# A change to a kernel

A Trainium2 kernel in raw Bass. Each change is traced through the code before it is run; then its result is given, and at the end why.

## The inputs

From the reference program:

~~~python
D_MODEL = 1024
BATCH = 1
SEQ = 256
DEPTH = 2
D_FF = 2816
N_EVEN = (DEPTH + 1) // 2
N_ODD = DEPTH // 2
N_ADA = 9
EPS = 1e-6
NEG_INF = -1e30
Q_BLOCK = 128
CONV_WIDTH = 512
CONV_GROUPS = 8
CONV_TAPS = 3
MLA_HEADS = 8
MLA_NOPE = 64
MLA_ROPE = 32
MLA_V = 64
Q_LORA = 256
KV_LORA = 128
ROPE_THETA = 10000.0
HY_IN = 3 * CONV_WIDTH + Q_LORA + KV_LORA + MLA_ROPE
HY_MIX = CONV_WIDTH + MLA_HEADS * MLA_V
NSA_HEADS = 16
NSA_KV_HEADS = 2
NSA_GROUP = NSA_HEADS // NSA_KV_HEADS
NSA_DK = 64
CMP_BLOCK = 32
CMP_STRIDE = 16
CMP_HID = 128
SLC_BLOCK = 64
N_SEL = 8
WINDOW = 512
FORCE_SCORE = 1e4
NSA_KV_W = 2 * NSA_KV_HEADS * NSA_DK
NSA_IN = NSA_HEADS * NSA_DK + 3 * NSA_KV_W + 3 * NSA_HEADS
N_MIXERS = 2
CONV_WIDTH_2 = 31
N_HEADS = 8
HEAD_DIM = 64
QK_WIDTH = N_HEADS * 2 * HEAD_DIM
V_WIDTH = N_HEADS * 2 * HEAD_DIM
RMS_EPS = 1e-6
SUBLN_EPS = 1e-5
LN_EPS = 1e-5
N_CONV_LAYERS = (DEPTH + 1) // 2
N_ATTN_LAYERS = DEPTH // 2
_drawn_inputs = setup_inputs
def setup_inputs(seed=0):
    out = dict(first_inputs(seed))
    for name, value in second_inputs(seed + 1).items():
        if name != "x":
            out[name + "_2"] = value
    return out
def setup_inputs(seed=0):
    import zlib
    import numpy as np
    out = dict(_drawn_inputs(seed))
    spreads = {}
    factors = {'norm_g': 3.615,
     'hy_q_norm': 8.0,
     'hy_kv_norm': 8.0,
     'nsa_cmp_pe': 21.264,
     'nsa_gate_b': 23.262,
     'attn_lambda_q1_2': 6.694,
     'attn_lambda_q2_2': 3.944,
     'conv_b_pw1_2': 2.667,
     'conv_ln_b_2': 2.809}
    for name, (base, spread) in spreads.items():
        noise = np.random.default_rng([zlib.crc32(name.encode()), seed]).standard_normal(out[name].shape)
        drawn = base * np.exp(spread * noise) if base else spread * noise
        out[name] = __import__('jax').numpy.asarray(drawn.astype(out[name].dtype))
    for name, factor in factors.items():
        out[name] = (out[name] * factor).astype(out[name].dtype)
    return out
~~~

## The kernel

This version passes the check below. Parts that the changes do not touch are left out, as marked.

~~~python
import math
from contextlib import ExitStack
from itertools import groupby
import numpy as np
import concourse.bass as bass
from concourse import mybir
F32 = mybir.dt.float32
F32R = mybir.dt.float32r
BF16 = mybir.dt.bfloat16
I32 = mybir.dt.int32
ALU = mybir.AluOpType
ACT = mybir.ActivationFunctionType
AXX = mybir.AxisListType.X
P = 128
T = 256
TT = T // P
D = 1024
KD = D // P
FF = 2816
STEP = 2 * P
NSTEP = FF // STEP
# ... lines 22 to 36 left out
    at = 0
# ... lines 38 to 49 left out
NCMP = (T - 32) // 16 + 1
# ... lines 51 to 66 left out
    def take(self, name, n=1):
        v = self.get(name, 0)
        self[name] = v + n
        return v
def program(nc, x_in, pos_in, vec_in, con_in, ada_in, stream_in, out):
    ctx = ExitStack()
    with ctx:
        def sb(name, shape, dt=F32):
            return ctx.enter_context(nc.sbuf_tensor(name, shape, dt))
        def ps(name, shape):
            return ctx.enter_context(nc.psum_tensor(name, shape, F32))
        def sem(name):
            return ctx.enter_context(nc.semaphore(name))
# ... lines 80 to 85 left out
        hf = sb("hf", [P, KD, T])
        h_hi = sb("h_hi", [P, KD, T], F32R)
        h_lo = sb("h_lo", [P, KD, T], F32R)
        silu = sb("silu", [P, 2 * T])
        gf = sb("gf", [P, 2 * T])
        g_hi = sb("g_hi", [P, 2 * T], F32R)
        g_lo = sb("g_lo", [P, 2 * T], F32R)
        z_hi = sb("z_hi", [P, 2 * T], F32R)
# ... lines 94 to 96 left out
        var = sb("var", [P, 8])
# ... lines 98 to 103 left out
        eps_ = sb("eps", [P, 2])
        ident = sb("ident", [P, P])
# ... lines 106 to 113 left out
        small = sb("small", [P, 208])
        hid = sb("hid", [P, 2 * NCMP])
        hid4 = sb("hid4", [P, 2, 4 * NCMP])
        qT = sb("qT", [P, KD, T])
        kT = sb("kT", [P, KD, T])
        vt = sb("vt", [P, TT, D])
        ot = sb("ot", [P, TT, D])
        pr = sb("pr", [P, 3, 2 * T])
        pT = sb("pT", [P, 2, 2 * T])
        nmax = sb("nmax", [P, 4, 4])
        sums = sb("sums", [P, 3, 8])
# ... lines 125 to 130 stand in the diff
        N = ps("N", [P, 512])
        x_loaded = sem("x_loaded")
# ... lines 133 to 154 left out
        hh_ready = sem("hh_ready")
        h_ready = sem("h_ready")
# ... lines 157 to 167 left out
        read_act = sem("read_act")
        read_dve = sem("read_dve")
# ... lines 170 to 177 left out
        p_ready = sem("p_ready")
        t_ready = sem("t_ready")
        pt_ready = sem("pt_ready")
        pv_done = sem("pv_done")
        o_read = sem("o_read")
        sqrt_ready = sem("sqrt_ready")
        yg_ready = sem("yg_ready")
# ... lines 185 to 190 stand in the diff
        blk_ready = sem("blk_ready")
        cmp_hi = sem("cmp_hi")
        cmp_in = sem("cmp_in")
# ... lines 194 to 199 stand in the diff
        dw_done = sem("dw_done")
# ... lines 201 to 206 left out
        def v(name, i=0, n=1, rows=slice(None)):
            at = VEC[name][0] + i
            return vec[rows, at:at + n]
# ... lines 210 to 212 left out
        def mm3(out_, w_hi, w_lo, r_hi, r_lo, start, stop, **kw):
            nc.tensor.matmul(out_, w_hi, r_hi, start=start, stop=False, **kw)
            nc.tensor.matmul(out_, w_hi, r_lo, start=False, stop=False, **kw)
            return nc.tensor.matmul(out_, w_lo, r_hi, start=False, stop=stop, **kw)
# ... lines 217 to 245 left out
        def ada_chunks(buf):
# ... lines 247 to 249 left out
            return [t[:, 2 * k:2 * k + 2, :].rearrange("p a b -> p (a b)") for t in
# ... lines 251 to 258 stand in the diff
            return Y[:, 2 * b:2 * b + 2, :].rearrange("p k t -> p (k t)") if b < 2 else AB[:, 0, :]
        def turn_bank(G):
            return Y[:, 4 + 2 * (G % 2):6 + 2 * (G % 2), :].rearrange("p k t -> p (k t)")
        def out_bank(bt):
            return M if bt % 2 == 0 else N
# ... lines 264 to 266 left out
        cos_, sin_ = ot[:, 1, 512:768], ot[:, 1, 768:1024]
# ... lines 268 to 275 stand in the diff
            gs = []
# ... lines 277 to 312 left out
        def diff_groups():
            gs = []
            for pair in range(4):
                for t in range(TT):
                    for h in (2 * pair, 2 * pair + 1):
                        gs.append(dict(
# ... lines 319 to 327 stand in the diff
        DEFERRED = (6, 8, 9, 11)
# ... lines 329 to 331 left out
        def y_bank(b):
            return Y[:, 2 * b:2 * b + 2, :].rearrange("p k t -> p (k t)")
# ... lines 334 to 351 left out
            def next_slab():
                j = c.take("slab")
                load(j % 3, j, j // 3)
# ... lines 355 to 418 left out
        def _(pe):
            c = Count()
            def slab():
                j = c.take("slab")
                pe.wait_ge(lo_done[j % 3], j // 3 + 1)
                return hi[j % 3], lo[j % 3], used[j % 3]
# ... lines 425 to 578 left out
            def result(*readers):
                o = c.take("res")
                old = c.setdefault("hist", [])
                if o >= 2:
                    for s_, n_ in old[o - 2]:
                        pe.wait_ge(s_, n_)
                old.append([r if isinstance(r, tuple) else (READERS[r], c.take("read_" + r) + 1) for r in readers])
                return AB[:, o % 2, :]
            def halves(bank):
                return [bank[:, 0:T], bank[:, T:2 * T]]
            def all_read():
                pe.wait_ge(read_act, c["read_a"])
                pe.wait_ge(read_dve, c["read_d"])
# ... lines 592 to 601 left out
            def tokens(outs, n):
                w_hi, w_lo, done = slab()
                for t in range(TT):
                    for k in range(KD):
                        mm = mm3(outs[t], h_hi[:, k, t * P:(t + 1) * P], h_lo[:, k, t * P:(t + 1) * P],
                                 w_hi[:, k * 2 * P:k * 2 * P + n], w_lo[:, k * 2 * P:k * 2 * P + n],
                                 k == 0, k == KD - 1)
                return mm.then_inc(done, 1)
# ... lines 610 to 623 left out
            def attention(groups, lead, beside=None):
                g0 = c.take("grp", len(groups))
                b0 = c.take("batch", groups[-1]["batch"] + 1)
                def scores(g):
# ... lines 628 to 644 left out
                    for u, (q_ap, k_ap, bias) in enumerate(gr["units"]):
                        out_ = score_bank(g, lead)[:, u * gr["room"]:u * gr["room"] + gr["nk"]]
                        nc.tensor.matmul(out_, q_ap, k_ap, start=True, stop=not bias)
                        for i, (b_at, l_ap, r_ap) in enumerate(bias):
                            mm = nc.tensor.matmul(out_[:, b_at:b_at + r_ap.shape[-1]], l_ap, r_ap, start=False,
                                                  stop=(i == len(bias) - 1))
# ... lines 651 to 657 stand in the diff
                        w = gr["heads"] * gr["room"]
# ... lines 659 to 665 stand in the diff
                                                     ident[:, :])
                            n += 1
                    mm.then_inc(t_ready, 1)
                def values(g):
                    G, gr = g0 + g, groups[g]
                    pe.wait_ge(pt_ready, G + 1)
                    if "values" in gr:
                        done, count = values_read[gr["values"]]
                        pe.wait_ge(done, count)
                    bt = b0 + gr["batch"]
                    if bt >= 2:
                        pe.wait_ge(o_read, bt - 1)
# ... lines 678 to 695 left out
            def hybrid():
# ... lines 697 to 724 left out
                for t in range(TT):
# ... lines 726 to 728 left out
                    mm.then_inc(res_ready if t == 0 else done, 1)
# ... lines 730 to 732 left out
                attention(mla_groups(), LEAD["mla"], {0: conv_slab("c"), 1: conv_slab("y"), 2: conv_slab("y")})
                pe.wait_ge(o_read, c["batch"])
# ... lines 735 to 796 stand in the diff
                out_product()
# ... lines 798 to 857 left out
                def queries(pair):
                    return lambda: (feature_half(0), feature_half(1))
                def keys(pair):
                    return lambda: feature_half(0)
                def keys_then_values(pair):
                    def run():
                        feature_half(1)
                        keys_read[pair] = c["read_a"]
                        token_half(0)
                    return run
                def values(pair):
                    def run():
                        token_half(1)
                        values_read[pair] = (read_act, c["read_a"])
# ... lines 872 to 875 left out
                attention(diff_groups(), LEAD["diff"], beside)
# ... lines 877 to 915 left out
        def _(act):
            c = Count()
            def link(ins):
                act_n = c.take("link") + 1
                ins.then_inc(act_link, 1)
                act.wait_ge(act_link, act_n)
# ... lines 922 to 926 left out
            def next_slab():
                if c.get("ahead", 0):
                    c["ahead"] -= 1
                else:
                    j = c.take("slab")
                    split(j % 3, j // 3)
# ... lines 933 to 1040 left out
            def ready(j):
                j += c["base"]
                act.wait_ge(used[j % 3], j // 3 + 1)
            def passing(n=1):
                act.wait_ge(res_ready, c.take("passing", n) + n)
            def halves(bank):
                return [bank[:, 0:T], bank[:, T:2 * T]]
            def bank():
                return AB[:, c.take("res") % 2, :]
            def read(ins):
                c.take("read_a")
# ... lines 1052 to 1062 stand in the diff
                    if "new" in gr:
# ... lines 1064 to 1069 stand in the diff
                        to_sums = sums[:, bt % 3, :]
                    for u in range(gr.get("heads", len(gr["units"]))):
                        at = u * gr["room"]
                        ins = nc.scalar.activation(
                            pr[:, G % 3, at:at + gr["nk"]], score_bank(s_, lead)[:, at:at + gr["nk"]], ACT.Exp,
                            bias=nmax[:, G % 4, u:u + 1], accum_out=to_sums[:, gr["sums"] + u:gr["sums"] + u + 1])
# ... lines 1076 to 1084 stand in the diff
                        scale = 1.0 if gain_ is None else gain_
                        nc.scalar.activation(h_hi[:, k, :], halves(bk)[cc], ACT.Copy, scale=scale
                                             ).then_inc(hh_ready, 1)
            def hybrid():
# ... lines 1089 to 1092 left out
                for n, (to, k1) in enumerate(((0, 2), (2, 1))):
# ... lines 1094 to 1096 left out
                    act.wait_ge(read_act, c["read_a"])
# ... lines 1098 to 1130 left out
                attention(mla_groups(), LEAD["mla"], {0: lambda: copy_u(3, 7), 1: next_slab, 2: next_slab, 3: next_slab})
# ... lines 1132 to 1135 left out
                for k in range(4):
                    nc.scalar.activation(h_hi[:, k, :], hf[:, 4 + k, :], ACT.Copy).then_inc(hh_ready, 1)
# ... lines 1138 to 1142 left out
            def nsa():
                start_mixer()
                for _ in range(3):
# ... lines 1146 to 1206 stand in the diff
            def conformer():
                start_mixer()
# ... lines 1209 to 1232 left out
            def diff():
# ... lines 1234 to 1236 left out
                def queries(pair):
                    ready(3 * pair)
                    read(nc.scalar.activation(qT[:, 2 * pair:2 * pair + 2, :].rearrange("p k t -> p (k t)"), bank(),
                                              ACT.Copy, scale=0.125))
                    next_slab()
                def keys(pair):
                    ready(3 * pair + 1)
                    b3 = bank().rearrange("p (h t) -> p h t", h=2)
                    h = 2 * pair
                    nc.scalar.activation(kz[0:64, h:h + 2, 0, :], b3[0:64, :, :], ACT.Copy)
                    read(nc.scalar.activation(kz[64:128, h:h + 2, 1, :], b3[64:128, :, :], ACT.Copy))
                    next_slab()
# ... lines 1249 to 1256 left out
                act.wait_ge(kt_zeroed, 2)
                queries(0)
                keys(0)
                values(0)
# ... lines 1261 to 1270 stand in the diff
                next_slab()
# ... lines 1272 to 1278 left out
        def _(dve):
            c = Count()
            def link(ins):
                n = c.take("link") + 1
                ins.then_inc(dve_link, 1)
                dve.wait_ge(dve_link, n)
# ... lines 1285 to 1288 left out
            def next_slab():
                if c.get("ahead", 0):
                    c["ahead"] -= 1
                else:
                    j = c.take("slab")
                    split(j % 3, j // 3)
# ... lines 1295 to 1589 left out
            def ready(j):
                j += c["base"]
                dve.wait_ge(used[j % 3], j // 3 + 1)
            def passing(n=1):
                dve.wait_ge(res_ready, c.take("passing", n) + n)
            def bank():
                return AB[:, c.take("res") % 2, :]
            def halves(bank_):
                return [bank_[:, 0:T], bank_[:, T:2 * T]]
# ... lines 1599 to 1604 stand in the diff
                b0 = c.take("batch", groups[-1]["batch"] + 1)
                for s_ in range(n + lead + 2):
                    if s_ < n:
                        G, gr = g0 + s_, groups[s_]
                        nu = gr.get("heads", len(gr["units"]))
                        dve.wait_ge(s_ready, G + 1)
# ... lines 1611 to 1616 stand in the diff
                        G, gr = g0 + s_ - lead, groups[s_ - lead]
                        dve.wait_ge(t_ready, G + 1)
                        if G >= 2:
                            dve.wait_ge(pv_done, G - 1)
# ... lines 1621 to 1637 stand in the diff
                        if gain_ is None:
                            ins = nc.vector.tensor_tensor(h_lo[:, k, :], halves(bk)[cc], h_hi[:, k, :].bitcast(F32),
# ... lines 1640 to 1643 left out
                        ins.then_inc(h_ready, 1)
            def hybrid():
# ... lines 1646 to 1708 left out
                def batch(t, bt):
                    reciprocals(bt, 8)
                    nc.vector.tensor_tensor(ot[:, t, 0:512].rearrange("p (h n) -> p h n", h=8),
                                            out_bank(bt)[:, :].rearrange("p (h n) -> p h n", h=8),
                                            rec[:, 0:8].unsqueeze(2).to_broadcast([P, 8, 64]), ALU.mult
                                            ).then_inc(o_read, 1)
                def gate_b(m, j):
                    def run():
                        ready(j)
                        y = hf[:, 4 + 2 * m:6 + 2 * m, :].rearrange("p k t -> p (k t)")
                        nc.vector.tensor_tensor(y, bank(), y, ALU.mult).then_inc(yc_done, 1)
                        next_slab()
# ... lines 1721 to 1723 left out
                attention(mla_groups(), LEAD["mla"], batch, {0: lambda: conv(3), 1: gate_b(0, 8), 2: gate_b(1, 9), 3: last})
                hh0 = c.take("hh", KD)
                c.take("h", KD)
                for k in range(4):
                    dve.wait_ge(hh_ready, hh0 + k + 1)
                    nc.vector.tensor_tensor(h_lo[:, k, :], hf[:, 4 + k, :], h_hi[:, k, :].bitcast(F32), ALU.subtract
                                            ).then_inc(h_ready, 1)
# ... lines 1731 to 1733 left out
            def nsa():
# ... lines 1735 to 1737 left out
                nc.vector.memset(kt3[64:128, :, 0, :], 0.0).then_inc(kt_zeroed, 1)
                nc.vector.tensor_reduce(head_of, ident[0:4 * NCMP, 0:4 * NCMP].rearrange("p (u n) -> p u n", u=4), AXX,
                                        ALU.add).then_inc(dve_link, 1)
                of_heads = c.take("link") + 1
# ... lines 1742 to 1748 stand in the diff
                    for half in range(2):
                        at = kv * 32 + half * 16
                        pe_ = vec[:, VEC["pe"][0] + at:VEC["pe"][0] + at + 16:2].unsqueeze(2).to_broadcast([P, 8, NCMP])
                        for g in range(2):
                            ins = nc.vector.tensor_tensor(to[:, g, 8 * half:8 * half + 8, :],
# ... lines 1754 to 1788 stand in the diff
                            bk[0:4 * NCMP, g * 64:(g + 1) * 64].unsqueeze(1).to_broadcast([4 * NCMP, 4, 64]),
# ... lines 1790 to 1796 stand in the diff
                    t, second = divmod(rest, 2)
                    if second:
                        w, at, to = 256, 8, silu
# ... lines 1800 to 1809 left out
                    nc.vector.tensor_tensor(to[:, 0:w].rearrange("p (h n) -> p h n", h=nh),
                                            out_bank(bt)[:, 0:w].rearrange("p (h n) -> p h n", h=nh),
                                            rec[:, at:at + nh].unsqueeze(2).to_broadcast([P, nh, 64]), ALU.mult
                                            ).then_inc(o_read, 1)
                    dve.wait_ge(o_read, bt + 1)
                    o = ot[:, t, 256 * j:256 * j + 256]
                    if second:
                        nc.vector.tensor_tensor(o, o, silu[:, 0:256], ALU.add).then_inc(nsa_ot, 1)
                        dve.wait_ge(nsa_ot, b_ // 2 + 1)
# ... lines 1819 to 1832 stand in the diff
                start_mixer()
# ... lines 1834 to 1875 left out
                for k in range(KD):
                    dve.wait_ge(hh_ready, hh0 + k + 1)
                    nc.vector.tensor_tensor(h_lo[:, k, :], kT[:, k, :], h_hi[:, k, :].bitcast(F32), ALU.subtract
                                            ).then_inc(h_ready, 1)
                next_slab()
                ahead()
            def diff():
                start_mixer()
                nc.vector.memset(kz[0:64, :, 1, :], 0.0)
                nc.vector.memset(kz[64:128, :, 0, :], 0.0).then_inc(kt_zeroed, 1)
                nc.vector.tensor_tensor(small[:, 4:6], v("lam", 0, 2), v("lam", 2, 2), ALU.mult).then_inc(lam_in, 1)
# ... lines 1887 to 1890 left out
                dve.wait_ge(lam_exp, 1)
# ... lines 1892 to 1919 stand in the diff
                c.take("h", KD)
                beside = {s_: next_slab for s_ in (0, 1, 3, 4, 5, 7, 8, 9, 11)}
                beside.update({12: lambda: (next_slab(), turn_pair(0)), 13: lambda: turn_pair(1)})
                attention(diff_groups(), LEAD["diff"], batch, beside)
# ... lines 1924 to 2006 left out
    parts = {
        "c": chunks_(i["c"]), "ada_b": chunks_(i["ada_b"]), "norm_g": chunks_(i["norm_g"]),
        "final_g": chunks_(i["final_g"]), "hy_conv": chunks_(i["hy_conv_w"]), "q_norm": chunks_(i["hy_q_norm"]),
        "kv_norm": chunks_(i["hy_kv_norm"]), "pe": pe, "ffn_pre": chunks_(i["ffn_norm_pre_2"]),
        "ffn_post": chunks_(i["ffn_norm_post_2"]), "mix_pre": chunks_(i["mix_norm_pre_2"]),
        "mix_post": chunks_(i["mix_norm_post_2"]), "b_pw1": chunks_(i["conv_b_pw1_2"]),
# ... lines 2013 to 2017 left out
    for name, (_, n) in VEC.items():
# ... lines 2019 to 2042 left out
~~~

## The check

Each version is built for the chip and then run in the instruction-level simulator with its race detector on. The run must end, and the outputs must be finite and agree with the reference within bounds. A version can fail by a data race, a semaphore race, a deadlock, NaN or inf, wrong values, a read of memory that it has not written, or a refusal by the build. The simulator fills memory that was never written with NaN and refuses most reads of bytes that still belong to an earlier tile.

## Change 1, to the kernel above

~~~diff
--- before.py
+++ after.py
@@ -125,6 +125,8 @@
         nsums = sb("nsums", [P, 2, 12])
         rec = sb("rec", [P, 12])
         gates = sb("gates", [P, TT, 48])
+        head_sq = sb("head_sq", [P, 2, 4])
+        ratio = sb("ratio", [P, 2, 2])
         Y = ps("Y", [P, KD, T])
         AB = ps("AB", [P, 2, 512])
         M = ps("M", [P, 512])
@@ -185,6 +187,7 @@
         acc_ready = sem("acc_ready")
         up_scaled = sem("up_scaled")
         ot_ready = sem("ot_ready")
+        maps_ready = sem("maps_ready")
         nsa_ot = sem("nsa_ot")
         turned = sem("turned")
         cmp_copied = sem("cmp_copied")
@@ -194,6 +197,8 @@
         hid_ready = sem("hid_ready")
         kt_zeroed = sem("kt_zeroed")
         gate_in = sem("gate_in")
+        gate_copied = sem("gate_copied")
+        gate_turned = sem("gate_turned")
         gate_ready = sem("gate_ready")
         diag_ready = sem("diag_ready")
         dw_part = sem("dw_part")
@@ -251,8 +256,8 @@
                     (kT[:, :, :], vt[:, :, :].rearrange("p a (b t) -> p (a b) t", t=T)) for k in range(KD // 2)]
         def first_bank(q):
             return [y_bank(2), AB[:, 0, :], AB[:, 1, :], y_bank(3)][q]
-        LEAD = {"mla": 1, "nsa": 1, "diff": 1}
-        NSA_SLABS = [4, 5, 6, 7, 8, 9, 10, 11, 0, 1, 2, 3, 12, 13, 14, 15]
+        LEAD = {"mla": 1, "nsa": 2, "diff": 1}
+        NSA_SLABS = [4, 5, 6, 10, 7, 9, 0, 11, 8, 1, 2, 3, 12, 13, 14, 15]
         DIFF_SLABS = [4 * part + j for j in range(4) for part in range(3)] + [12, 13, 14, 15]
         def score_bank(g, lead):
             b = g % (lead + 1)
@@ -268,8 +273,10 @@
         blocks = [hf[:, 2 * kv:2 * kv + 2, :].rearrange("p k t -> p (k t)")[:, 0:32 * NCMP] for kv in range(2)]
         kcz = small[:, 8:8 + 4 * NCMP].rearrange("p (m n) -> p m n", m=2)
         vblk = [hf[0:4 * NCMP, 6 + g, :] for g in range(2)]
+        gate_rows = vt[0:48, 0, 512:768]
         head_of = small[0:4 * NCMP, 72:76]
         TAPS = 31
+        diff_sums = sums[:, :, :].rearrange("p a b -> p (a b)")[:, 0:16].rearrange("p (s u) -> p s u", s=4)
         taps_dve = [DVE_TAPS] * (KD - 2) + [15, 15]
         diag = [a.rearrange("p t (n m) -> p (t n) m", m=P) for a in (vt, ot)]
         def mla_groups():
@@ -319,9 +326,8 @@
                             units=[(qT[:, h, t * P:(t + 1) * P], kz[:, h, m, :],
                                     [(0, slope_b[:, h, :], dist_b[:, t, :])]) for m in range(2)],
                             nk=T, room=T, tiles=TT, batch=2 * pair + t, sums=(h % 2) * 2,
-                            keys=pair, values=pair,
-                            pv=[(((h % 2) * 2 + m) * P, [vt[:, j, h * P:(h + 1) * P] for j in range(TT)])
-                                for m in range(2)]))
+                            keys=pair, values=pair, maps=1,
+                            pv=[((h % 2) * P, [vt[:, j, h * P:(h + 1) * P] for j in range(TT)])]))
             return gs
         def step_slots(j):
             return [((j + r) % 3, (j + r) // 3 - 1) for r in range(3)]
@@ -651,7 +657,10 @@
                     mm.then_inc(s_ready, 1)
                 def transposes(g):
                     G, gr = g0 + g, groups[g]
-                    pe.wait_ge(p_ready, G + 1)
+                    if "maps" in gr:
+                        pe.wait_ge(maps_ready, g + 1)
+                    else:
+                        pe.wait_ge(p_ready, G + 1)
                     if G >= 2:
                         pe.wait_ge(pt_ready, G - 1)
                     if gr.get("flat"):
@@ -659,7 +668,7 @@
                         nc.tensor.transpose(turn_bank(G)[0:w, 0:P], pr[:, G % 3, 0:w], ident[:, :]).then_inc(t_ready, 1)
                         return
                     n = 0
-                    for u in range(len(gr["units"])):
+                    for u in range(gr.get("maps", len(gr["units"]))):
                         for t in range(gr["tiles"]):
                             at = u * gr["room"] + t * P
                             mm = nc.tensor.transpose(turn_bank(G)[:, n * P:(n + 1) * P], pr[:, G % 3, at:at + P],
@@ -735,62 +744,89 @@
                 turn(4)
                 out_product()
             def nsa():
-                by_chunk([result("m"), result("m")])
-                for j in (2, 3):
-                    features(halves(result("a")))
-                tokens(halves(result("d")), 2 * P)
-                bank = result("g")
-                tokens([bank[:, 0:48], bank[:, 48:96]], 48)
-                all_read()
-                for kv in range(2):
+                by_chunk([y_bank(0), y_bank(1)])
+                features(halves(result("a")))
+                def parts(w, outs, which):
+                    w_hi, w_lo, done = w
+                    for i in which:
+                        cc, k = divmod(i, KD)
+                        at = k * 2 * P + cc * P
+                        mm = mm3(outs[cc], w_hi[:, at:at + P], w_lo[:, at:at + P], h_hi[:, k, :], h_lo[:, k, :],
+                                 k == 0, k == KD - 1)
+                        if i == 2 * KD - 1:
+                            mm.then_inc(done, 1)
+                def compressed(kv, between):
                     w_hi, w_lo, done = slab()
                     pe.wait_ge(cmp_in, kv + 1)
-                    bank = result("h")
+                    out_ = (M, N)[kv][:, 0:2 * NCMP]
                     th, tl = ((g_hi, g_lo), (z_hi, z_lo))[kv]
                     for j in range(16):
-                        mm = mm3(bank[:, 0:2 * NCMP], w_hi[:, j * P:(j + 1) * P], w_lo[:, j * P:(j + 1) * P],
+                        mm = mm3(out_, w_hi[:, j * P:(j + 1) * P], w_lo[:, j * P:(j + 1) * P],
                                  th[:, j * 2 * NCMP:(j + 1) * 2 * NCMP], tl[:, j * 2 * NCMP:(j + 1) * 2 * NCMP],
                                  j == 0, j == 15)
-                    mm.then_inc(done, 1)
-                features(halves(result("a")))
+                        if j == 15:
+                            mm.then_inc(done, 1)
+                        between(j)
+                held = {}
+                def window_keys(j):
+                    if j == 3:
+                        held["w"], held["outs"] = slab(), halves(result("a"))
+                    if j >= 3:
+                        parts(held["w"], held["outs"], range(3 * (j - 3) // 2, 3 * (j - 2) // 2) if j < 13 else
+                              range(15, 16) if j == 13 else ())
+                compressed(0, window_keys)
+                w_hi, w_lo, done = slab()
+                for k in range(KD):
+                    at = k * 2 * P
+                    mm = mm3(y_bank(2)[0:48, 0:T], w_hi[:, at:at + 48], w_lo[:, at:at + 48], h_hi[:, k, :], h_lo[:, k, :],
+                             k == 0, k == KD - 1)
+                mm.then_inc(done, 1)
+                held["w"], held["outs"] = slab(), halves(result("a"))
                 keys_read["q", 0] = c["read_a"]
+                parts(held["w"], held["outs"], range(KD))
+                pe.wait_ge(gate_copied, 1)
+                for t in range(TT):
+                    mm = nc.tensor.transpose(y_bank(3)[:, t * 48:(t + 1) * 48], gate_rows[:, t * P:(t + 1) * P],
+                                             ident[0:48, 0:48])
+                mm.then_inc(gate_turned, 1)
+                compressed(1, lambda j: parts(held["w"], held["outs"], [KD + j // 2] if j % 2 else ()))
+                tokens(halves(result("d")), 2 * P)
+                all_but_queries = c["read_d"]
                 pe.wait_ge(hid_ready, 2)
-                bank = result("a")
-                nc.tensor.matmul(bank[:, 0:2 * NCMP], v("cmp_w2k", 0, 128), hid[:, :], start=True, stop=True
+                c.take("read_a")
+                nc.tensor.matmul(M[:, 64:64 + 2 * NCMP], v("cmp_w2k", 0, 128), hid[:, :], start=True, stop=True
                                  ).then_inc(res_ready, 1)
                 keys_read["cmp", 0] = c["read_a"]
-                bank = result("d")
+                c.take("read_d")
                 for g in range(2):
-                    mm = nc.tensor.matmul(bank[0:4 * NCMP, g * 64:(g + 1) * 64], hid4[:, g, :], v("cmp_w2v", 0, 64),
-                                          start=True, stop=True)
+                    mm = nc.tensor.matmul(N[0:4 * NCMP, P + g * 64:P + (g + 1) * 64], hid4[:, g, :],
+                                          v("cmp_w2v", 0, 64), start=True, stop=True)
                 mm.then_inc(res_ready, 1)
                 values_read["cmp", 0] = (read_dve, c["read_d"])
+                pe.wait_ge(read_dve, all_but_queries)
+                pe.wait_ge(gate_in, 1)
                 held = {}
+                single = [(read_dve, all_but_queries)]
+                def only(reader):
+                    pe.wait_ge(*single[-1])
+                    single.append(reader)
+                    return AB[:, 1, :]
                 def query_part(j, part):
-                    def run():
-                        if part == 0:
-                            held["slab"], held["outs"] = slab(), halves(result("a"))
-                            keys_read["q", j] = c["read_a"]
-                        w_hi, w_lo, done = held["slab"]
-                        cc, k0 = part // 2, KD // 2 * (part % 2)
-                        for k in range(k0, k0 + KD // 2):
-                            at = k * 2 * P + cc * P
-                            mm = mm3(held["outs"][cc], w_hi[:, at:at + P], w_lo[:, at:at + P], h_hi[:, k, :],
-                                     h_lo[:, k, :], k == 0, k == KD - 1)
-                        if part == 3:
-                            mm.then_inc(done, 1)
-                    return run
+                    if part == 0:
+                        held["w"], held["outs"] = slab(), halves(only((read_act, c.take("read_a") + 1)))
+                        keys_read["q", j] = c["read_a"]
+                    parts(held["w"], held["outs"], (2 * part, 2 * part + 1))
                 def turn_pair(pair):
                     pe.wait_ge(nsa_ot, 2 * pair + 2)
-                    bank = result((h_ready, c["h"] + 2 * pair + 2))
+                    bank = only((h_ready, c["h"] + 2 * pair + 2))
                     for cc in range(2):
                         for t in range(TT):
                             at = (2 * pair + cc) * P
                             mm = nc.tensor.transpose(bank[:, cc * T + t * P:cc * T + (t + 1) * P],
                                                      ot[:, t, at:at + P], ident[:, :])
                     mm.then_inc(turned, 1)
-                beside = {8 * (j - 1) + s_: query_part(j, part) for j in range(1, 4)
-                          for part, s_ in enumerate((1, 2, 4, 5))}
+                beside = {8 * (j - 1) + s_: (lambda j=j, some=some: [query_part(j, part) for part in some])
+                          for j in range(1, 4) for s_, some in enumerate(((0,), (1,), (2,), (3,), (4,), (5, 6), (7,)))}
                 beside.update({25: lambda: turn_pair(0), 27: lambda: turn_pair(1), 30: lambda: turn_pair(2)})
                 attention(nsa_groups(), LEAD["nsa"], beside)
                 turn_pair(3)
@@ -1052,11 +1088,14 @@
                 ins.then_inc(read_act, 1)
             def operand():
                 return c.take("hh", KD)
-            def attention(groups, lead, beside=None):
+            def attention(groups, lead, beside=None, evict=None):
                 g0 = c.take("grp", len(groups))
                 b0 = c.take("batch", groups[-1]["batch"] + 1)
                 for s_, gr in enumerate(groups):
                     G, bt = g0 + s_, b0 + gr["batch"]
+                    if evict and s_ >= lead + 2 and groups[s_ - lead - 1]["batch"] != groups[s_ - lead - 2]["batch"]:
+                        act.wait_ge(pv_done, G - lead - 1)
+                        evict(groups[s_ - lead - 2]["batch"], b0)
                     act.wait_ge(m_ready, G + 1)
                     if G >= 3:
                         act.wait_ge(t_ready, G - 2)
@@ -1064,6 +1103,10 @@
                         if gr["new"] and gr["sums"] == 4 and gr["batch"] >= 4:
                             act.wait_ge(o_read, bt - 3)
                         to_sums = nsums[:, gr["batch"] // 2 % 2, :]
+                    elif "maps" in gr:
+                        if gr["batch"] >= 4:
+                            act.wait_ge(ot_ready, gr["batch"] // 2 - 1)
+                        to_sums = diff_sums[:, gr["batch"] % 4, :]
                     else:
                         if gr["sums"] == 0 and bt >= 3:
                             act.wait_ge(o_read, bt - 2)
@@ -1076,9 +1119,13 @@
                     ins.then_inc(p_ready, 1)
                     if beside and s_ in beside:
                         beside[s_]()
-            def turn(n_chunks, gain_=None, first=0):
+                for g in range(len(groups) - lead - 2, len(groups)):
+                    if evict and (g == len(groups) - 1 or groups[g + 1]["batch"] != groups[g]["batch"]):
+                        act.wait_ge(pv_done, g0 + g + 1)
+                        evict(groups[g]["batch"], b0)
+            def turn(n_chunks, gain_=None, first=0, bk=None):
                 for m in range(n_chunks // 2):
-                    bk = bank()
+                    bk = bank() if bk is None else bk
                     act.wait_ge(turned, c.take("turned") + 1)
                     for cc in range(2):
                         k = first + 2 * m + cc
@@ -1146,61 +1193,62 @@
                     next_slab()
                 for kv in range(2):
                     ready(kv)
-                    bk = bank()
                     to = (silu, gf)[kv]
-                    b3, t3 = (a.rearrange("p (g t) -> p g t", g=2) for a in (bk, to[:, :]))
+                    b3, t3 = (a.rearrange("p (g t) -> p g t", g=2) for a in (y_bank(kv), to[:, :]))
                     nc.scalar.activation(t3[0:64, :, :], b3[0:64, :, :], ACT.Copy)
                     nc.scalar.activation(t3[64:128, :, 0:T - 1], b3[64:128, :, 1:T], ACT.Copy
                                          ).then_inc(cmp_copied, 1)
                     next_slab()
-                act.wait_ge(kt_zeroed, 1)
-                for n in range(2):
-                    ready(2 + n)
+                    act.wait_ge(blk_ready, kv + 1)
+                    nc.scalar.activation((g_hi, z_hi)[kv][:, 0:32 * NCMP], blocks[kv], ACT.Copy).then_inc(cmp_hi, 1)
+                def keys(n, j):
+                    ready(j)
                     bk = bank()
                     k3 = kT[:, 4 * n:4 * n + 4, :].rearrange("p (g m) t -> p g m t", g=2)
                     b3 = bk.rearrange("p (g t) -> p g t", g=2)
                     nc.scalar.activation(k3[0:64, :, 0, :], b3[0:64, :, :], ACT.Copy)
                     read(nc.scalar.activation(k3[64:128, :, 1, :], b3[64:128, :, :], ACT.Copy))
-                    next_slab()
-                    act.wait_ge(blk_ready, n + 1)
-                    nc.scalar.activation((g_hi, z_hi)[n][:, 0:32 * NCMP], blocks[n], ACT.Copy).then_inc(cmp_hi, 1)
-                c.take("res", 2)
+                act.wait_ge(kt_zeroed, 1)
+                keys(0, 2)
+                next_slab()
+                ready(3)
+                nc.scalar.activation(hid[:, :], M[:, 0:2 * NCMP], ACT.Silu).then_inc(hid_ready, 1)
+                next_slab()
+                keys(1, 4)
+                next_slab()
+                ready(5)
+                nc.scalar.activation(gate_rows, y_bank(2)[0:48, 0:T], ACT.Copy).then_inc(gate_copied, 1)
                 next_slab()
                 act.wait_ge(gate_in, 1)
                 nc.scalar.activation(gates[:, :, :], gates[:, :, :], ACT.Sigmoid).then_inc(gate_ready, 1)
-                next_slab()
-                for kv in range(2):
-                    ready(6 + kv)
-                    bk = bank()
-                    if kv == 0:
-                        ins = nc.scalar.activation(hid[:, :], bk[:, 0:2 * NCMP], ACT.Silu)
-                    else:
-                        for g in range(2):
-                            ins = nc.scalar.activation(
-                                hid4[:, g, :].rearrange("p (u n) -> p u n", u=4),
-                                bk[:, g:g + 2 * (NCMP - 1) + 1:2].unsqueeze(1).to_broadcast([P, 4, NCMP]), ACT.Silu)
-                    ins.then_inc(hid_ready, 1)
-                    next_slab()
-                def queries(j):
-                    ready(8 + j)
-                    read(nc.scalar.activation(qT[:, 2 * j:2 * j + 2, :].rearrange("p k t -> p (k t)"), bank(), ACT.Copy,
+                ready(7)
+                for g in range(2):
+                    ins = nc.scalar.activation(
+                        hid4[:, g, :].rearrange("p (u n) -> p u n", u=4),
+                        N[:, g:g + 2 * (NCMP - 1) + 1:2].unsqueeze(1).to_broadcast([P, 4, NCMP]), ACT.Silu)
+                ins.then_inc(hid_ready, 1)
+                def queries(j, bk):
+                    ready((6, 9, 10, 11)[j])
+                    read(nc.scalar.activation(qT[:, 2 * j:2 * j + 2, :].rearrange("p k t -> p (k t)"), bk, ACT.Copy,
                                               scale=0.125))
-                queries(0)
+                queries(0, bank())
+                c.take("res")
+                next_slab()
+                nc.scalar.activation(eps_[:, 1:2], eps_[:, 0:1], ACT.Exp)
+                next_slab()
                 passing()
-                bk = bank()
-                nc.scalar.activation(kcz[0:64, 0, :], bk[0:64, 0:2 * NCMP], ACT.Copy)
-                read(nc.scalar.activation(kcz[64:128, 1, :], bk[64:128, 0:2 * NCMP], ACT.Copy))
+                nc.scalar.activation(kcz[0:64, 0, :], M[0:64, 64:64 + 2 * NCMP], ACT.Copy)
+                read(nc.scalar.activation(kcz[64:128, 1, :], M[64:128, 64:64 + 2 * NCMP], ACT.Copy))
                 c.take("passing")
-                c.take("res")
-                next_slab()
                 operand()
                 def turn_pair(pair):
-                    turn(2, first=2 * pair)
-                beside = {8 * (j - 1) + 6: (lambda j=j: queries(j)) for j in range(1, 4)}
-                beside.update({8 * (j - 1) + 7: next_slab for j in range(1, 4)})
+                    turn(2, first=2 * pair, bk=AB[:, 1, :])
+                beside = {8 * (j - 1) + 6: (lambda j=j: queries(j, AB[:, 1, :])) for j in range(1, 4)}
+                beside.update({9: next_slab, 17: next_slab})
                 beside.update({25: lambda: turn_pair(0), 27: lambda: turn_pair(1), 30: lambda: turn_pair(2)})
                 attention(nsa_groups(), LEAD["nsa"], beside)
                 turn_pair(3)
+                next_slab()
                 sqrt_table()
                 next_slab()
                 ahead()
@@ -1261,10 +1309,21 @@
                 passing()
                 nc.scalar.activation(small[:, 6:8], bank()[:, 0:2], ACT.Exp, scale=float(P)).then_inc(lam_exp, 1)
                 operand()
+                def evict(b_, b0):
+                    pair, t = divmod(b_, 2)
+                    if pair >= 2 and t == 0:
+                        act.wait_ge(ot_ready, pair - 1)
+                    at = pair * 2 * P
+                    o = out_bank(b0 + b_)[:, 0:2 * P]
+                    nc.scalar.activation(ot[:, t, at:at + 2 * P], o, ACT.Copy)
+                    for h in range(2):
+                        ins = nc.scalar.activation(hf[:, b_, h * P:(h + 1) * P], o[:, h * P:(h + 1) * P], ACT.Square,
+                                                   accum_out=head_sq[:, pair % 2, 2 * t + h:2 * t + h + 1])
+                    ins.then_inc(o_read, 1)
                 beside = {4 * (pair - 1) + i: (lambda run=run, pair=pair: run(pair)) for pair in range(1, 4)
                           for i, run in ((0, queries), (2, keys), (3, values))}
                 beside.update({12: lambda: turn_pair(0), 13: lambda: turn_pair(1)})
-                attention(diff_groups(), LEAD["diff"], beside)
+                attention(diff_groups(), LEAD["diff"], beside, evict)
                 turn_pair(2)
                 turn_pair(3)
                 sqrt_table()
@@ -1599,6 +1658,14 @@
             def reciprocals(bt, n):
                 link(nc.vector.tensor_scalar(rec[:, 0:n], sums[:, bt % 3, 0:n], 1e-20, None, ALU.max))
                 link(nc.vector.reciprocal(rec[:, 0:n], rec[:, 0:n]))
+            def combine(G, gr):
+                s_ = diff_sums[:, gr["batch"] % 4, gr["sums"]:gr["sums"] + 2]
+                r = ratio[:, G % 2, :]
+                dve.wait_ge(p_ready, G + 1)
+                link(nc.vector.reciprocal(r[:, 0:1], s_[:, 1:2]))
+                link(nc.vector.tensor_scalar(r[:, 1:2], s_[:, 0:1], r[:, 0:1], small[:, 204:205], ALU.mult, ALU.mult))
+                p1, p2 = pr[:, G % 3, 0:T], pr[:, G % 3, T:2 * T]
+                nc.vector.scalar_tensor_tensor(p1, p2, r[:, 1:2], p1, ALU.mult, ALU.add).then_inc(maps_ready, 1)
             def attention(groups, lead, batch, beside=None):
                 n = len(groups)
                 g0 = c.take("grp", n)
@@ -1611,6 +1678,8 @@
                         sc = score_bank(s_, lead)[:, 0:nu * gr["room"]].rearrange("p (u r) -> p u r", u=nu)[:, :, 0:gr["nk"]]
                         nc.vector.tensor_reduce(nmax[:, G % 4, 0:nu], sc, AXX, ALU.max, negate=True
                                                 ).then_inc(m_ready, 1)
+                    if 1 <= s_ <= n and "maps" in groups[s_ - 1]:
+                        combine(g0 + s_ - 1, groups[s_ - 1])
                     if beside and s_ in beside:
                         beside[s_]()
                     if lead <= s_ < n + lead:
@@ -1621,17 +1690,20 @@
                         if gr.get("flat"):
                             r, w = gr["heads"] * gr["room"], P
                         else:
-                            r, w = P, len(gr["units"]) * gr["tiles"] * P
+                            r, w = P, gr.get("maps", len(gr["units"])) * gr["tiles"] * P
                         nc.vector.tensor_copy(pT[0:r, G % 2, 0:w], turn_bank(G)[0:r, 0:w]).then_inc(pt_ready, 1)
                     if s_ >= lead + 2:
                         g = s_ - lead - 2
                         if g == n - 1 or groups[g + 1]["batch"] != groups[g]["batch"]:
-                            dve.wait_ge(pv_done, g0 + g + 1)
                             bt = groups[g]["batch"]
+                            if "maps" in groups[g]:
+                                dve.wait_ge(o_read, b0 + bt + 1)
+                            else:
+                                dve.wait_ge(pv_done, g0 + g + 1)
                             batch(bt, b0 + bt)
-            def turn(n_chunks, gain_=None, first=0):
+            def turn(n_chunks, gain_=None, first=0, bk=None):
                 for m in range(n_chunks // 2):
-                    bk = bank()
+                    bk = bank() if bk is None else bk
                     dve.wait_ge(hh_ready, c["hh"] - KD + first + 2 * m + 2)
                     for cc in range(2):
                         k = first + 2 * m + cc
@@ -1742,7 +1814,6 @@
                 for _ in range(3):
                     next_slab()
                 for kv in range(2):
-                    c.take("res")
                     dve.wait_ge(cmp_copied, kv + 1)
                     src = (silu, gf)[kv][:, :].rearrange("p (g n j s) -> p g j n s", g=2, j=8, s=2)
                     to = blocks[kv].rearrange("p (j n g) -> p g j n", n=NCMP, g=2)
@@ -1754,35 +1825,32 @@
                                                           src[:, g, :, half:half + NCMP, 0], pe_, ALU.add)
                     ins.then_inc(blk_ready, 1)
                     next_slab()
-                for kv in range(2):
-                    next_slab()
                     dve.wait_ge(cmp_hi, kv + 1)
                     th, tl = ((g_hi, g_lo), (z_hi, z_lo))[kv]
                     nc.vector.tensor_tensor(tl[:, 0:32 * NCMP], blocks[kv], th[:, 0:32 * NCMP].bitcast(F32),
                                             ALU.subtract).then_inc(cmp_in, 1)
-                c.take("res", 2)
-                ready(4)
-                nc.vector.tensor_copy(vt[:, :, 0:2 * P], bank().rearrange("p (a b) -> p a b", a=TT)
-                                      ).then_inc(read_dve, 1)
-                c.take("read_d")
-                next_slab()
-                ready(5)
-                nc.vector.tensor_tensor(gates[:, :, :], bank()[:, 0:96].rearrange("p (a b) -> p a b", a=TT),
+                c.take("res", 3)
+                for _ in range(3):
+                    next_slab()
+                dve.wait_ge(gate_turned, 1)
+                nc.vector.tensor_tensor(gates[:, :, :], y_bank(3)[:, 0:96].rearrange("p (a b) -> p a b", a=TT),
                                         v("gate_b", 0, 48).unsqueeze(1).to_broadcast([P, TT, 48]), ALU.add
                                         ).then_inc(gate_in, 1)
                 next_slab()
-                c.take("res", 4)
                 dve.wait_ge(gate_ready, 1)
                 for t in range(TT):
                     g0 = gates[:, t, 0:48:3]
                     link(nc.vector.tensor_scalar(g0, g0, small[:, t:t + 1], None, ALU.mult))
-                for _ in range(2):
-                    next_slab()
+                next_slab()
+                ready(8)
+                nc.vector.tensor_copy(vt[:, :, 0:2 * P], bank().rearrange("p (a b) -> p a b", a=TT)
+                                      ).then_inc(read_dve, 1)
+                c.take("read_d")
                 def compressed_values():
                     c.take("passing")
                     passing()
                     dve.wait_ge(dve_link, of_heads)
-                    bk = bank()
+                    bk = N[:, P:2 * P]
                     for g in range(2):
                         ins = nc.vector.tensor_tensor(
                             vblk[g].rearrange("p (u d) -> p u d", u=4),
@@ -1790,7 +1858,6 @@
                             head_of.unsqueeze(2).to_broadcast([4 * NCMP, 4, 64]), ALU.mult)
                     ins.then_inc(read_dve, 1)
                     c.take("read_d")
-                    c.take("res", 3)
                     next_slab()
                 def batch(b_, bt):
                     j, rest = divmod(b_, 4)
@@ -1819,14 +1886,15 @@
                     else:
                         link(nc.vector.tensor_tensor(o, gf[:, 0:256], gf[:, 256:512], ALU.add))
                 def turn_pair(pair):
-                    turn(2, first=2 * pair)
+                    turn(2, first=2 * pair, bk=AB[:, 1, :])
                 c.take("hh", KD)
                 c.take("h", KD)
-                beside = {8 * (j - 1) + 7: next_slab for j in range(1, 4)}
+                beside = {10: next_slab, 18: next_slab}
                 beside.update({0: compressed_values, 25: lambda: turn_pair(0), 27: lambda: turn_pair(1),
                                30: lambda: turn_pair(2)})
                 attention(nsa_groups(), LEAD["nsa"], batch, beside)
                 turn_pair(3)
+                next_slab()
                 next_slab()
                 ahead()
             def conformer():
@@ -1892,28 +1960,20 @@
                 c.take("passing")
                 link(nc.vector.tensor_scalar(small[:, 204:205], small[:, 7:8], small[:, 6:7], -LAMBDA_INIT,
                                              ALU.subtract, ALU.add))
-                def head_norms(pair):
-                    sq = hf[:, 0:2, :].rearrange("p t (h n) -> p t h n", h=2)
+                def batch(b_, bt):
+                    pair, t = divmod(b_, 2)
+                    if t == 0:
+                        return
+                    first = diff_sums[:, 2 * pair % 4:2 * pair % 4 + 2, 0:4:2]
+                    v4 = var[:, 0:4]
+                    link(nc.vector.scalar_tensor_tensor(v4.rearrange("p (t h) -> p t h", t=TT), first, 1e-5, first,
+                                                        ALU.mult, ALU.mult))
+                    link(nc.vector.scalar_tensor_tensor(v4, head_sq[:, pair % 2, :], 1.0 / P, v4, ALU.mult, ALU.add))
+                    rsqrt(rec[:, 0:4], v4, gf[:, 0:4])
                     o = ot[:, :, pair * 2 * P:(pair + 1) * 2 * P].rearrange("p t (h n) -> p t h n", h=2)
-                    link(nc.vector.tensor_tensor(sq, o, o, ALU.mult))
-                    link(nc.vector.tensor_reduce(rec[:, 0:4].rearrange("p (t h) -> p t h", t=TT), sq, AXX, ALU.add))
-                    link(nc.vector.tensor_scalar(var[:, 0:4], rec[:, 0:4], 1.0 / P, 1e-5, ALU.mult, ALU.add))
-                    rsqrt(rec[:, 0:4], var[:, 0:4], gf[:, 0:4])
                     nc.vector.tensor_tensor(o, o, rec[:, 0:4].rearrange("p (t h) -> p t h", t=TT).unsqueeze(3
                                             ).to_broadcast([P, TT, 2, P]), ALU.mult).then_inc(ot_ready, 1)
-                def batch(b_, bt):
-                    hp, t = divmod(b_, 2)
-                    reciprocals(bt, 4)
-                    link(nc.vector.tensor_scalar(rec[:, 1:4:2], rec[:, 1:4:2], small[:, 204:205], None, ALU.mult))
-                    g4 = gf[:, :].rearrange("p (h n) -> p h n", h=4)
-                    link(nc.vector.tensor_tensor(g4, out_bank(bt)[:, :].rearrange("p (h n) -> p h n", h=4),
-                                                 rec[:, 0:4].unsqueeze(2).to_broadcast([P, 4, P]), ALU.mult))
-                    nc.vector.tensor_tensor(ot[:, t, hp * 2 * P:(hp + 1) * 2 * P].rearrange("p (h n) -> p h n", h=2),
-                                            g4[:, 0:4:2, :], g4[:, 1:4:2, :], ALU.add).then_inc(o_read, 1)
-                    dve.wait_ge(o_read, bt + 1)
-                    if t == 1:
-                        head_norms(hp)
-                        dve.wait_ge(ot_ready, hp + 1)
+                    dve.wait_ge(ot_ready, pair + 1)
                 def turn_pair(pair):
                     turn(2, gain_=gain[:, 0:1], first=2 * pair)
                 c.take("hh", KD)
~~~

### Trace

1. The diff, in order.
- New `head_sq`, `ratio`, and semaphores `maps_ready`, `gate_copied`, `gate_turned`.
- `LEAD["nsa"]` goes from 1 to 2; `NSA_SLABS` is reordered; `gate_rows` is a view of `vt`, and `diff_sums` a view of `sums`.
- Diff groups carry `maps=1` and a single `pv`; the PE waits `maps_ready` and transposes one map.
- PE `nsa` interleaves projections, moves results to Y, M and N, and gives later work AB[1].
- ACT gains `evict`, takes over `o_read` in diff, and has a new `nsa` order.
- DVE gains `combine`, waits `o_read`, has a new `nsa` order and a new head norm.

2. Does the combined map compute the same result? `r[:,1]` = s1/s2 · `small[:,204]`, and that cell holds −λ. So `p1` becomes p1 − λ(s1/s2)p2, which is s1 times the wanted map. The norm uses `head_sq`/P + 1e-5·s1². The factor s1 cancels, so the algebra holds. `link` waits stand between each producer and its scalar use, which the Trainium skill requires for a Vector read after write.

3. Are the diff buffers reused safely? `pr` slot G%3: ACT waits `t_ready` ≥ G−2, so transpose G−3 has finished. That transpose waited for `maps_ready`, which follows both DVE reads. `diff_sums` occupies 16 of the 24 columns. Batch 4 waits `ot_ready` ≥ 1 and batch 6 waits ≥ 2, which are the norms of pairs 0 and 1. `head_sq` slot pair%2 is rewritten for pair 2 after `ot_ready` ≥ 1. These close.

4. Can `evict` form a cycle? At s_=4, groups[2] and groups[1] differ in batch, so ACT waits `pv_done` ≥ g0+2 and evicts batch 0. Group 1 needs `pt_ready` 2, from DVE iteration 2, whose `combine(1)` needs only exp 1. DVE waits for batch 0's `o_read` in iteration 4, after copying group 3. In the tail, g=13 evicts batch 6 and g=15 batch 7; g=14 does nothing. Eight evictions result, with no cycle in the printed lines.

5. Are PSUM banks shared wrongly in nsa? With lead 2, scores use Y pair 0, Y pair 1 and AB[0]; turns use `y_bank(2)` and `y_bank(3)`; side work uses AB[1]. ACT has read `y_bank(2)` by `gate_copied`, which the PE waits for. DVE has read `y_bank(3)` by `gate_in`, also awaited. M and N are reused for the second MLP products only after `hid_ready` ≥ 2. AB[1] first waits `read_dve` for the token values. The query reader recorded by `only` orders the next use. No conflict shows.

6. Does the interleaving cover every product? `window_keys` gives item 0 at j=3, items 1 and 2 at j=4, items 13 and 14 at j=12, and item 15 at j=13. For queries 0, `range(KD)` gives 0..7 and the odd j give 8..15. The later query lists hold eight parts of two items. Each slab's `done` fires once.

7. How many slabs does the PE consume in nsa? Two in `by_chunk`, one in `features`, slab 3 and slab 4 in the first compressed part, then gates 5, queries 6, compressed 7, tokens 8, queries 9, 10 and 11. That is 12. `out_product` brings the list to the 16 entries of `NSA_SLABS`, whose last four (12..15) are untouched.

8. Do the splitters produce 16? In ACT before the change: 3 at the start, 2 with `cmp_copied`, 2 in the keys loop, 1 after `c.take("res", 2)`, 1 after the sigmoid, 2 in the hidden loop, 1 after `kcz`, 3 beside attention, 1 at the end: 16. After the change: 3, 2, then one each after `keys(0, 2)`, `hid`, `keys(1, 4)`, `gate_rows`, `queries(0, ...)` and the `Exp`, making 11; then steps 9 and 17 make 13; then two at the end make 15. One call is gone.

9. Does DVE make it up? Before: 3+2+2+1+1+2+1+3+1 = 16. After: 3, 2, the `for _ in range(3)` making 8, one after `gate_in` 9, one after the gate scaling 10, `compressed_values` 11, steps 10 and 18 making 13, two at the end 15. It is short by the same one. The new line totals of the two hunks (62 and 32) agree with the lines counted, so none was overlooked.

10. What does the shortage do? `next_slab` either decrements `c["ahead"]` or takes exactly one number and splits it. Calls 0..10 come before or at attention's start, step 9/10 gives slab 11, step 17/18 gives 12, and the end gives 13 and 14. Slab 15 is not covered by these calls. The PE's `slab()` waits `lo_done[j % 3]` ≥ j//3+1 for every number. The body of `ahead()` is left out. If it runs a fixed number ahead, its first split is slab 15, and `c["ahead"]` then credits later sections with one slab more than was prepared for them. The splitters stay one behind the PE. A shifted `base` could also make a `ready` await an earlier slab.

11. Could the neighbouring schedule explain 15? Diff's ACT has twelve calls in `queries`, `keys` and `values` plus one after `sqrt_table`, which fits 16 with three at the start. The loads are not edited in the diff. Only an `ahead` that catches up by itself would absorb the missing call, and no printed line shows this.

12. Forecast: the attention rewrite and bank moves close on `maps_ready`, `o_read`, `ot_ready`, `gate_in` and `hid_ready`. The riskiest place is the split count: 15 calls on both ACT and DVE against 16 slabs taken by the PE. It would likely be met as a deadlock. The doubt left is the hidden `ahead()`.

Verdict before the run: it deadlocks (chance of passing: 36 in 100).

### Result

The version failed with a data race.

~~~text
PsumBankConflict: PSUM bank conflict (core 0): DVE READ(AB) and the earlier Activation READ(AB) both use PSUM bank 4, partitions 0-31, and nothing orders them: the earlier instruction is Activation instruction #151 and engine DVE is only synchronized with Activation instructions through #149.
Prior Instruction I-9722 : ACT Activation out=[dt.float32r@h_hi_set+1792:[[2048, 128], [1, 256]]] in=[dt.float32@AB_set+256:[[1024, 128], [1, 256]], 0, 1, 0] func=ActivationFunctionType.Copy  update:S[hh_ready]++1
Current Instruction I-11808 : DVE TensorTensor wait:S[hh_ready]>=22 out=[dt.float32r@h_lo_set+1024:[[2048, 128], [1, 256]]] in=[dt.float32@AB_set:[[1024, 128], [1, 256]], dt.float32@h_hi_set+1024:[[2048, 128], [1, 256]]] op=AluOpType.subtract  update:S[h_ready]++1
~~~

## Trying a fix

Activation instruction #151 reads AB+256, bank 0 of AB, for h_hi+1792, which is chunk 7. DVE reads AB+0 for chunk 4 and waits only for hh_ready 22. Both fit one turn of four chunks with first=4. The line "bk = bank() if bk is None else bk" overwrites its own parameter: m=0 draws a bank, and m=1 finds it set and reads that bank again instead of AB[:, 1, :]. Chunk 7 then meets DVE's chunk 4. A repair must draw anew per m; Activation and DVE carry the same slip. Separately, step 8 and step 9 count 15 nsa slab calls on each engine against 16 taken by the PE. Steps 9 and 17, or 10 and 18, fit slabs 12 and 13, so the missing call belongs before them.

~~~diff
--- before.py
+++ after.py
@@ -1125,6 +1125,7 @@
                         evict(groups[g]["batch"], b0)
             def turn(n_chunks, gain_=None, first=0, bk=None):
+                fixed = bk
                 for m in range(n_chunks // 2):
-                    bk = bank() if bk is None else bk
+                    bk = bank() if fixed is None else fixed
                     act.wait_ge(turned, c.take("turned") + 1)
                     for cc in range(2):
@@ -1241,4 +1242,5 @@
                 read(nc.scalar.activation(kcz[64:128, 1, :], M[64:128, 64:64 + 2 * NCMP], ACT.Copy))
                 c.take("passing")
+                next_slab()
                 operand()
                 def turn_pair(pair):
@@ -1703,6 +1705,7 @@
                             batch(bt, b0 + bt)
             def turn(n_chunks, gain_=None, first=0, bk=None):
+                fixed = bk
                 for m in range(n_chunks // 2):
-                    bk = bank() if bk is None else bk
+                    bk = bank() if fixed is None else fixed
                     dve.wait_ge(hh_ready, c["hh"] - KD + first + 2 * m + 2)
                     for cc in range(2):
@@ -1847,4 +1850,5 @@
                                       ).then_inc(read_dve, 1)
                 c.take("read_d")
+                next_slab()
                 def compressed_values():
                     c.take("passing")
~~~

Each pass of turn again takes its own AB bank, and nsa still gets AB[:, 1, :] at every call. The added calls bring both splitters back to 16 slabs. Slab 11 needs the slot of slab 8, whose product comes before attention, so no cycle shows. The left-out ahead() and split remain a risk, as do nsa and diff orders that the first message may have hidden. Chance of passing: 66 in 100.

The patched version passed the check.

The run confirms the patch as a whole; the patched version was not run on a chip. The patch cures the bank fault, adds no wait to `turn` and gives up nothing of the change. The four-chunk calls of `turn` on Activation and DVE stand in left-out lines; that one of them is at fault is read from the chunks and offsets in the message. The run did not test the two added `next_slab()` calls alone, so it does not show that the version lacking them stalls. They could also stand at an early step of `beside`, before steps 9 and 10.

## Why change 1 failed

The rule that decides the case is in the Trainium skill's page on PSUM: ScalarE and VectorE must not be in one bank and quadrant at the same time, even when both only read. Before the change `bk = bank()` ran on each trip, so successive trips alternated between the two banks of AB. A chip would be harmed: the collision is possible there, and the later pair of chunks would be read from the wrong bank in any case (values not run).

The trace in hindsight. No step visited the `turn` hunks, and the listing in step 1 did not name `bk=None`. Step 5 cleared bank sharing for nsa alone, where an explicit `bk=AB[:, 1, :]` and two chunks hide the fault. Step 12 then closed the "bank moves" as a whole. Running `turn` for two trips with `bk=None` would have shown one bank twice.

The recount in steps 7 to 9 stands: 16 slabs against 15 `next_slab` calls on each splitter. The patched version adds one call on each and passes with 16. The deadlock predicted in step 12 was not run, and step 10's account of `ahead()` was conjecture. Step 12 ranked it first although the faulty assignment stands in the printed `turn`. The default calls of four chunks are left out on Activation and DVE, but the PE's printed `turn(4)` points to one.

To carry over. When a shared helper gains an optional argument, run its loop for at least two trips with the default, and check whether assigning to the argument freezes a bank, or any other value, that each trip used to draw anew for the unchanged callers.
